# A change to a kernel

A Trainium2 kernel in Tile. Each change is traced through the code before it is run; then its result is given, and at the end why.

## The inputs

From the reference program:

~~~python
D_MODEL = 1024
BATCH = 1
SEQ = 512
DEPTH = 1
ATTN_HEADS = 8
HEAD_DIM = 64
ATTN_WIDTH = ATTN_HEADS * HEAD_DIM
LRU_WIDTH = D_MODEL - ATTN_WIDTH
LRU_BLOCKS = 8
LRU_BLOCK_DIM = LRU_WIDTH // LRU_BLOCKS
MIX_WIDTH = ATTN_WIDTH + LRU_WIDTH
IN_WIDTH = 4 * ATTN_WIDTH + 2 * LRU_WIDTH
MOBA_BLOCK = 256
MOBA_TOPK = 3
QUERY_CHUNK = 8
CONV_WIDTH = 4
LRU_C = 8.0
ROPE_THETA = 10000.0
EPS = 1e-6
kernel_name = "hymba_moba_rglru_block"
_drawn_inputs = setup_inputs
def setup_inputs(seed: int = 0) -> dict:
    key = jax.random.key(seed)
    ks = jax.random.split(key, 20)
    f32 = jnp.float32
    nrm = lambda k, shape, s: jax.random.normal(k, shape, f32) * s
    u = jax.random.uniform(ks[13], (DEPTH, LRU_WIDTH), f32, 0.9, 0.999)
    a0 = u ** (1.0 / LRU_C)
    lru_lambda = jnp.log(a0) - jnp.log1p(-a0)
    return {
        "x": nrm(ks[0], (BATCH, SEQ, D_MODEL), 1.0),
        "c": nrm(ks[1], (BATCH, D_MODEL), 1.0),
        "w_mod": nrm(ks[2], (DEPTH, D_MODEL, 3 * D_MODEL), 0.5 * D_MODEL ** -0.5),
        "b_mod": nrm(ks[3], (DEPTH, 3 * D_MODEL), 0.01),
        "norm_gain": 1.0 + nrm(ks[4], (DEPTH, D_MODEL), 0.02),
        "w_in": nrm(ks[5], (DEPTH, D_MODEL, IN_WIDTH), D_MODEL ** -0.5),
        "conv_w": nrm(ks[6], (DEPTH, CONV_WIDTH, LRU_WIDTH), CONV_WIDTH ** -0.5),
        "conv_b": nrm(ks[7], (DEPTH, LRU_WIDTH), 0.01),
        "w_rgate": nrm(ks[8], (DEPTH, LRU_BLOCKS, LRU_BLOCK_DIM, LRU_BLOCK_DIM), LRU_BLOCK_DIM ** -0.5),
        "b_rgate": nrm(ks[9], (DEPTH, LRU_BLOCKS, LRU_BLOCK_DIM), 0.01),
        "w_igate": nrm(ks[10], (DEPTH, LRU_BLOCKS, LRU_BLOCK_DIM, LRU_BLOCK_DIM), LRU_BLOCK_DIM ** -0.5),
        "b_igate": nrm(ks[11], (DEPTH, LRU_BLOCKS, LRU_BLOCK_DIM), 0.01),
        "lru_lambda": lru_lambda,
        "attn_out_gain": 1.0 + nrm(ks[14], (DEPTH, ATTN_WIDTH), 0.02),
        "lru_out_gain": 1.0 + nrm(ks[15], (DEPTH, LRU_WIDTH), 0.02),
        "w_out": nrm(ks[16], (DEPTH, MIX_WIDTH, D_MODEL), MIX_WIDTH ** -0.5),
        "final_gain": 1.0 + nrm(ks[17], (D_MODEL,), 0.02),
    }
def setup_inputs(seed=0):
    import zlib
    import numpy as np
    out = dict(_drawn_inputs(seed))
    spreads = {}
    factors = {'b_mod': 6.109,
     'norm_gain': 8.0,
     'conv_b': 8.0,
     'w_rgate': 2.699,
     'b_rgate': 64.0,
     'b_igate': 64.0,
     'attn_out_gain': 34.192,
     'lru_out_gain': 32.214,
     'final_gain': 8.583}
    for name, (base, spread) in spreads.items():
        noise = np.random.default_rng([zlib.crc32(name.encode()), seed]).standard_normal(out[name].shape)
        drawn = base * np.exp(spread * noise) if base else spread * noise
        out[name] = __import__('jax').numpy.asarray(drawn.astype(out[name].dtype))
    for name, factor in factors.items():
        out[name] = (out[name] * factor).astype(out[name].dtype)
    return out
~~~

## The kernel

This version passes the check below. Parts that the changes do not touch are left out, as marked.

~~~python
from contextlib import ExitStack
import concourse.bass as bass
import concourse.tile as tile
from concourse import mybir
from concourse._compat import with_exitstack
F32 = mybir.dt.float32
F32R = mybir.dt.float32r
AF = mybir.ActivationFunctionType
OP = mybir.AluOpType
PSUM = bass.MemoryType.PSUM
S = 512
D = 1024
NT = S // 128
ND = D // 128
EPS = 1e-6
BIG = 3.0e38
LRU_C = 8.0
NFIRST = 7
CB0, CB1 = 6.5, 1.5
MOVE = 3.4
V_GAIN, V_SHIFT, V_SCALE, V_GATE = 0, 8, 16, 24
V_CW, V_CB, V_BR, V_BI, V_LAM, V_AG, V_LG = 32, 48, 52, 56, 60, 64, 68
V_C = 72
NV = 80
UNITS = ["a0", "v0", "v1", "v2", "v3", "a1", "k2", "q2", "k3", "q3", "a2", "a3", "x3", "l0", "l1", "l2", "l3"]
SHUF = [(i + 16) % 32 for i in range(32)]
class Buf:
    def __init__(self, pool, shape, dt=F32, name="b", kind=None):
        self.pool, self.shape, self.dt, self.name, self.kind = pool, shape, dt, name, kind
        self.tile, self.writer, self.readers, self.users, self.end = None, None, [], 0, 0.0
    def __getitem__(self, key):
        return self.tile[key]
class Op:
    def __init__(self, eng, cost, fn, r, w, due, table, lat, after, alt):
        self.eng, self.cost, self.fn, self.r, self.w = eng, cost, fn, r, w
        self.due, self.table, self.lat, self.after = due, table, lat, after
        self.ways = {eng: (cost, fn)}
        if alt:
            self.ways[alt[0]] = alt[1:]
        self.deps, self.outs, self.left = [], [], 0
    def ready(self, eng, own):
        return max([self.after] + [d.end + (own if d.eng == eng else d.lat) for d in self.deps])
class Plan:
    WINDOW = {"t2": 9.15, "t4": 14.0, "t8": 20.57, "ps": 5.33}
    LOAD_TABLE = 1.283
    SELF = {"PE": 0.0, "V": 0.11, "A": 0.05, "G": 0.13, "SP": 0.0}
    def __init__(self, slots, limits):
        self.ops, self.slots, self.limits = [], slots, limits
    def op(self, eng, cost, fn, r=(), w=(), due=None, table=None, lat=0.25, after=0.0, alt=None):
        o = Op(eng, cost, fn, list(r), list(w), due, table, lat, after, alt)
        deps = set()
        for b in o.r:
            if b.writer is not None:
                deps.add(b.writer)
        for b in o.w:
            if b.writer is not None:
                deps.add(b.writer)
            deps.update(b.readers)
        for b in o.r:
            b.readers.append(o)
        for b in o.w:
            b.writer, b.readers = o, []
        for b in set(o.r) | set(o.w):
            b.users += 1
        deps.discard(o)
        o.deps = list(deps)
        for d in deps:
            d.outs.append(o)
        o.left = len(deps)
        self.ops.append(o)
        return o
    def emit(self, make):
        for o in reversed(self.ops):
            t = 1e9 if o.due is None else o.due
            for c in o.outs:
                t = min(t, c.due - o.cost - o.lat - (0.6 if c.eng == "PE" and o.eng != "PE" else 0.0))
            o.due = t
        free, table, now = {"SP": 1.65}, "silu", 0.0
        heap = {p: [0.0] * n for p, n in self.slots.items()}
        count = {k: 0 for k in self.limits}
        avail = {}
        for n, o in enumerate(self.ops):
            o.n = n
            if not o.left:
                for e in o.ways:
                    avail.setdefault(e, []).append(o)
        todo = len(self.ops)
        while todo:
            best = None
            for eng, ops in avail.items():
                cands = []
                for o in ops:
                    t = max(free.get(eng, 0.6), o.ready(eng, self.SELF[eng]))
                    new = [b for b in o.w if b.tile is None and b.pool in heap]
                    ok = True
                    need = {}
                    for b in new:
                        h = heap[b.pool]
                        k = need[b.pool] = need.get(b.pool, 0) + 1
                        if len(h) < k or (b.kind and count[b.kind] >= self.limits[b.kind]):
                            ok = False
                            break
                        t = max(t, h[k - 1], o.due - self.WINDOW[b.pool])
                    if ok:
                        cands.append((t, o))
                if not cands:
                    continue
                first = min(t for t, _ in cands)
                t, o = min(((t, o) for t, o in cands if t <= first + 0.12),
                           key=lambda c: (c[1].due + (4.1 if c[1].table and c[1].table != table else 0.0), c[1].n))
                if best is None or t < best[0]:
                    best = (t, o, eng)
            if best is None:
                raise RuntimeError("no instruction can be placed: " + str({
                    e: [(o.due, [b.name for b in o.w]) for o in ops[:4]] for e, ops in avail.items()}))
            t, o, o.eng = best
            o.cost, o.fn = o.ways[o.eng]
            now = max(now, t)
            for b in o.w:
                if b.tile is None:
                    if b.pool in heap:
                        heap[b.pool].sort()
                        heap[b.pool].pop(0)
                        if b.kind:
                            count[b.kind] += 1
                    b.tile = make(b)
            end = t + o.cost
            if o.table and o.table != table:
                end += self.LOAD_TABLE
                table = o.table
            o.fn()
            free[o.eng] = o.end = end
            for e in o.ways:
                avail[e].remove(o)
            for b in set(o.r) | set(o.w):
                b.users -= 1
                b.end = max(b.end, end)
                if not b.users and b.pool in heap:
                    heap[b.pool].append(b.end + (0.2 if b.pool == 'ps' else 0.2))
                    heap[b.pool].sort()
                    if b.kind:
                        count[b.kind] -= 1
            for c in o.outs:
                c.left -= 1
                if not c.left:
                    for e in c.ways:
                        avail.setdefault(e, []).append(c)
            todo -= 1
        return now
@with_exitstack
def tile_hymba_block(ctx: ExitStack, tc: tile.TileContext, x, wss, wgt, win0, wv, winr,
                     wo, wg, vecs, fgain, consts, out):
    nc = tc.nc
    V, A, G, PE, SP = nc.vector, nc.scalar, nc.gpsimd, nc.tensor, nc.sync
    N2, N4, N8 = 41, 21, 3
    pools = {
        "fix": ctx.enter_context(tc.tile_pool(name="fix", bufs=1)),
        "t2": ctx.enter_context(tc.tile_pool(name="t2", bufs=N2)),
        "t4": ctx.enter_context(tc.tile_pool(name="t4", bufs=N4)),
        "t8": ctx.enter_context(tc.tile_pool(name="t8", bufs=N8)),
        "ps": ctx.enter_context(tc.tile_pool(name="ps", bufs=8, space=PSUM)),
        "c": ctx.enter_context(tc.tile_pool(name="c", bufs=40)),
    }
    ctx.enter_context(tc.manual_schedule())
    def make(b):
        if b.pool == "fix":
            return pools["fix"].tile(b.shape, b.dt, name=b.name)
        return pools[b.pool].tile(b.shape, b.dt, name=b.name, tag=b.pool)
    plan = Plan({"t2": N2, "t4": N4, "t8": N8, "ps": 8, "c": 40}, {"side": 6})
    plan.WINDOW = dict(plan.WINDOW, c=1e9)
    op = plan.op
    def t2(name, dt=F32):
        return Buf("t2", [128, 512], dt, name)
    def t4(name, dt=F32, shape=(128, 1024)):
        return Buf("t4", list(shape), dt, name)
    def bank(name, kind=None):
        return Buf("ps", [128, 512], F32, name, kind)
    def col(name):
        return Buf("c", [128, 2], F32, name)
    def fix(name, shape, dt=F32):
        return Buf("fix", list(shape), dt, name)
    def dv(n, ptr=0):
        return 0.075 + n / 960.0 + 0.06 * ptr
    def dv2(n, ptr=0):
        return 0.14 + n / 1920.0 + 0.06 * ptr
    def ac(n, ptr=0, acc=0):
        return 0.09 + n / 1200.0 + 0.1 * ptr + 0.1 * acc
    def acp(n, ptr=0, acc=0):
        return ac(n, ptr, acc) - 0.039
    def copy(n, dst, src, r, w, due=None, psum=False, after=0.0):
        op("A", acp(n) if psum else ac(n), lambda: A.copy(dst(), src()), r, w, due, after=after,
           alt=("V", dv(n) if psum else dv2(n), lambda: V.tensor_copy(dst(), src())))
    def pe(n, passes=1):
        return passes * n / 2250.0
    def load(dst, src, due, view=None, kb=512, after=0.0):
        op("SP", kb / (290.0 if due < -88 else 390.0), lambda: SP.dma_start(dst[:] if view is None else view(dst), src), [], [dst], due, lat=1.1, after=after)
    def mm3(ps, lh, ll, rh, rl, start, stop):
        PE.matmul(ps, lh, rh, start=start, stop=False)
        PE.matmul(ps, lh, rl, start=False, stop=False)
        PE.matmul(ps, ll, rh, start=False, stop=stop)
    def split(src, new, name, n, due=None, scale=None, behind=()):
        hi, lo = new(name + "h", F32R), new(name + "l", F32R)
        if scale is None:
            copy(n, lambda: hi[:], lambda: src[:], [src, *behind], [hi], due)
            op("V", dv(n), lambda: V.tensor_sub(lo[:], src[:], hi[:].bitcast(F32)), [src, hi], [lo], due)
        else:
            op("A", ac(n), lambda: A.activation(hi[:], src[:], AF.Copy, scale=scale), [src], [hi], due)
            op("V", dv(n), lambda: V.scalar_tensor_tensor(lo[:], src[:], scale, hi[:].bitcast(F32),
                                                          op0=OP.mult, op1=OP.subtract), [src, hi], [lo], due)
        return hi, lo
    def like(t):
        return lambda name, dt: t4(name, dt, t.shape)
    def t_first(d):
        return 15.0 + 4.79 * d
    T_REST, STEP = 53.6, 0.94
    def t_step(n):
        return T_REST + STEP * n
    T_OUT = t_step(8 * len(UNITS))
    xt = [t4(f"x{t}") for t in range(NT)]
    vec, ident, cst = fix("vec", [128, NV]), fix("ident", [128, 128]), fix("cst", [128, 1536])
    load(vec, vecs, -100, kb=72)
    load(xt[0], x[0:128, :], -99)
    load(xt[1], x[128:256, :], -97)
    load(ident, consts[:, 1536:1664], -98, kb=64)
    load(xt[2], x[256:384, :], -96)
    load(xt[3], x[384:512, :], -95)
    ws, w0 = {}, {}
    for d in range(ND):
        if d == 0:
            ws[d] = [[t2(f"ws0{j}{n}") for n in range(2)] for j in range(2)]
            for j in (1, 0):
                for n in range(2):
                    load(ws[d][j][n], wss[d][:, j, n * 512:(n + 1) * 512], -93 - j + 0.2 * n, kb=256)
        elif d < 4:
            ws[d] = [t4(f"ws{d}{j}") for j in range(2)]
            for j in (1, 0):
                load(ws[d][j], wss[d][:, j], -90 + 3 * (d - 1) - j)
        else:
            b = Buf("t8", [128, 2, 1024], F32, f"ws{d}")
            load(b, wss[d], t_first(d) - 9, kb=1024)
            ws[d] = [b, b]
        w0[d] = t4(f"w0_{d}", F32, (128, 128 * NFIRST))
        load(w0[d], win0[d], t_first(d) - 8.9 if d >= 4 else -92 + 3 * d, kb=448)
    load(cst, consts[:, 0:1536], t_first(8) - 7, kb=768)
    epsc, ones, junk, ccol = fix("epsc", [128, 1]), fix("ones", [128, 1]), fix("junk", [128, 1]), fix("ccol", [128, ND])
    op("V", 0.1, lambda: V.memset(epsc[:], EPS), [], [epsc], 0)
    op("V", 0.1, lambda: V.memset(ones[:], 1.0), [], [ones], 0)
    op("A", 0.1, lambda: A.activation(ccol[:], vec[:, V_C:V_C + ND], AF.Silu), [vec], [ccol], -5, "silu")
    op("A", 0.1, lambda: A.activation(junk[:], epsc[:], AF.Sqrt), [epsc, ccol], [junk], -4, "sqrt")
    cb = t4("cb")
    for half in range(2):
        ps = bank("cp")
        s = slice(half * 512, (half + 1) * 512)
        def spread(ps=ps, half=half):
            for j in range(4):
                PE.transpose(ps[:, j * 128:(j + 1) * 128], ccol[:, half * 4 + j:half * 4 + j + 1].to_broadcast([128, 128]),
                             ident[:])
        op("PE", 0.85, spread, [ccol, ident], [ps], 2)
        copy(512, lambda s=s: cb[:, s], lambda ps=ps: ps[:], [ps], [cb], CB0 + CB1 * half, True)
    scr = [t4("scr0"), t4("scr1")]
    xps = [bank(f"xp{d}") for d in range(ND - 1)]
    for t in range(NT):
        ss = col("ss")
        if t < 1:
            op("V", dv(1024), lambda t=t, ss=ss: V.scalar_tensor_tensor(
                scr[0][:], xt[t][:], 1.0, xt[t][:], op0=OP.mult, op1=OP.mult, accum_out=ss[:, 0:1]),
               [xt[t]], [scr[0], ss], 4 + t)
        else:
            op("A", ac(1024, 0, 1), lambda t=t, ss=ss: A.activation(
                scr[1][:], xt[t][:], AF.Square, accum_out=ss[:, 0:1]), [xt[t]], [scr[1], ss], 4 + t, after=0.0)
        op("A", 0.2, lambda ss=ss: A.activation(ss[:, 1:2], ss[:, 0:1], AF.Sqrt, bias=epsc[:], scale=1.0 / D),
           [ss, epsc], [ss], 4 + t, "sqrt")
        op("V", 0.1, lambda ss=ss: V.reciprocal(ss[:, 0:1], ss[:, 1:2]), [ss], [ss], 4 + t)
        if t == NT - 1:
            op("A", ac(1024, 1), lambda t=t, ss=ss: A.activation(xt[t][:], xt[t][:], AF.Copy, scale=ss[:, 0:1]),
               [ss, xt[t]], [xt[t]], 4 + t)
        else:
            op("V", dv2(1024, 1), lambda t=t, ss=ss: V.tensor_scalar(xt[t][:], xt[t][:], ss[:, 0:1], None, op0=OP.mult),
               [ss, xt[t]], [xt[t]], 4 + t)
        for d in range(ND - 1):
            op("PE", 0.2, lambda t=t, d=d: PE.transpose(xps[d][:, t * 128:(t + 1) * 128], xt[t][:, d * 128:(d + 1) * 128],
                                                        ident[:]), [xt[t], ident], [xps[d]], 5 + t + 1.0 * d)
    h = [t2(f"h{d}") for d in range(ND)]
    hh = [t2(f"h{d}h", F32R) for d in range(ND)]
    hl = [t2(f"h{d}l", F32R) for d in range(ND)]
    acc = [bank(f"acc{j}") for j in range(NFIRST)]
    op("V", 0.1, lambda: V.tensor_scalar(vec[:, V_SCALE:V_SCALE + ND], vec[:, V_SCALE:V_SCALE + ND], 1.0, None,
                                         op0=OP.add), [vec], [vec], -3)
    gcols = []
    def part(d, j):
        return ws[d][j][:, j] if d >= 4 else ws[d][j][:]
    for d in range(ND):
        sc = col("sc") if d else fix("sc0", [128, 4])
        g = col("g")
        gcols.append(g)
        for j in (1, 0):
            if d == 0:
                for n in range(2):
                    op("V", dv(512), lambda j=j, n=n, sc=sc: V.scalar_tensor_tensor(
                        ws[0][j][n][:], ws[0][j][n][:], 1.0, cb[:, n * 512:(n + 1) * 512], op0=OP.mult, op1=OP.mult,
                        accum_out=sc[:, 2 * n + j:2 * n + j + 1]), [ws[0][j][n], cb], [ws[0][j][n], sc])
                op("V", 0.07, lambda j=j, sc=sc: V.tensor_add(sc[:, j:j + 1], sc[:, j:j + 1], sc[:, 2 + j:3 + j]), [sc], [sc])
                continue
            op("V", dv(1024), lambda d=d, j=j, sc=sc: V.scalar_tensor_tensor(
                part(d, j), part(d, j), 1.0, cb[:], op0=OP.mult, op1=OP.mult, accum_out=sc[:, j:j + 1]),
               [ws[d][j], cb], [ws[d][j], sc], None, after=13.12 if d == 1 else 0.0)
        op("V", 0.2, lambda d=d, sc=sc, g=g: V.tensor_scalar(
            g[:, 1:2], sc[:, 1:2], vec[:, V_SCALE + d:V_SCALE + d + 1], vec[:, V_GAIN + d:V_GAIN + d + 1],
            op0=OP.add, op1=OP.mult), [sc, vec], [g])
        op("V", 0.1, lambda d=d, sc=sc, g=g: V.tensor_add(
            g[:, 0:1], sc[:, 0:1], vec[:, V_SHIFT + d:V_SHIFT + d + 1]), [sc, vec], [g])
    for d in range(ND):
        g = gcols[d]
        src = xps[0] if d == 0 else h[d]
        if 0 < d < ND - 1:
            copy(512, lambda d=d: h[d][:], lambda d=d: xps[d][:], [xps[d]], [h[d]], t_first(0) + 0.4 * d, True,
                 after=t_first(0) - 0.2 if d > 1 else 0.0)
        elif d == ND - 1:
            xp = bank("xp7")
            def tr7(xp=xp):
                for t in range(NT):
                    PE.transpose(xp[:, t * 128:(t + 1) * 128], xt[t][:, D - 128:], ident[:])
            op("PE", 0.5, tr7, xt + [ident], [xp], t_first(3))
            copy(512, lambda: h[ND - 1][:], lambda xp=xp: xp[:], [xp], [h[ND - 1]], psum=True)
        for o in (hh[d], h[d]):
            op("A", ac(512, 2), lambda o=o, src=src, g=g: A.activation(
                o[:], src[:], AF.Identity, bias=g[:, 0:1], scale=g[:, 1:2]), [src, g], [o])
        op("V", dv(512), lambda d=d: V.tensor_sub(hl[d][:], h[d][:], hh[d][:].bitcast(F32)),
           [h[d], hh[d]], [hl[d]])
        wh, wl = split(w0[d], like(w0[d]), f"w0{d}", 128 * NFIRST, behind=[] if d else [g])
        for n, (a, b) in enumerate(((wh, hh[d]), (wl, hh[d]), (wh, hl[d]))):
            for j in range(NFIRST):
                op("PE", pe(512), lambda a=a, b=b, j=j, first=(d == 0 and n == 0), last=(d == ND - 1 and n == 2):
                   PE.matmul(acc[j][:], a[:, j * 128:(j + 1) * 128], b[:], start=first, stop=last),
                   [a, b], [acc[j]], t_first(d) + 0.62 * n + 0.21 * j)
    sp8, spt = fix("sp8", [128, 3, 4]), fix("spt", [128, 4, 4])
    lam = lambda: vec[:, V_LAM:V_LAM + 4]
    e_, s_, p_, q_ = (lambda i=i: spt[:, i] for i in range(4))
    def sp(eng, fn, due=None, table=None):
        op(eng, 0.2 if eng == "G" else 0.1, fn, [vec, spt], [spt], T_REST + 10, table, after=T_REST - 4)
    sp("G", lambda: G.tensor_scalar(p_(), lam(), -1.0, None, op0=OP.mult), t_first(3))
    sp("V", lambda: V.tensor_tensor(q_(), p_(), lam(), op=OP.min), t_first(4))
    sp("A", lambda: A.activation(e_(), q_(), AF.Exp), T_REST + 4, "exp")
    sp("G", lambda: G.tensor_scalar(s_(), e_(), 2.0, None, op0=OP.add))
    sp("V", lambda: V.reciprocal(s_(), s_()))
    sp("G", lambda: G.tensor_tensor(s_(), s_(), e_(), op=OP.mult))
    sp("G", lambda: G.tensor_tensor(q_(), s_(), s_(), op=OP.mult))
    sp("G", lambda: G.tensor_scalar(e_(), q_(), 1.0 / 17, 1.0 / 15, op0=OP.mult, op1=OP.add))
    for n in (13, 11, 9, 7, 5, 3, 1):
        sp("G", lambda: G.tensor_tensor(e_(), e_(), q_(), op=OP.mult))
        sp("G", lambda n=n: G.tensor_scalar(e_(), e_(), 1.0 / n, None, op0=OP.add))
    sp("G", lambda: G.tensor_tensor(e_(), e_(), s_(), op=OP.mult))
    sp("G", lambda: G.tensor_scalar(p_(), p_(), 0.0, None, op0=OP.max))
    sp("G", lambda: G.tensor_scalar(e_(), e_(), 2.0, None, op0=OP.mult))
    sp("G", lambda: G.tensor_tensor(s_(), e_(), p_(), op=OP.add))
    for i, k in enumerate((LRU_C, -LRU_C, -2 * LRU_C)):
        op("G", 0.19, lambda i=i, k=k: G.tensor_scalar(sp8[:, i], s_(), k, None, op0=OP.mult), [spt], [sp8], T_REST + 20)
    QK = {}
    def rope(ps, name, scale, due):
        sh, a = t2("sh"), t2("ra")
        op("V", dv(512), lambda: V.stream_shuffle(sh[:], ps[:], SHUF), [ps], [sh], due)
        op("V", dv(512), lambda: V.tensor_mul(a[:], ps[:], cst[:, 0:512]), [ps, cst], [a], due + 0.1)
        op("V", dv(512), lambda: V.tensor_mul(sh[:], sh[:], cst[:, 512:1024]), [sh, cst], [sh], due + 0.8)
        op("V", dv(512), lambda: V.tensor_add(a[:], a[:], sh[:]), [a, sh], [a])
        hl = parts(a, name, scale)
        QK[name] = stack(hl, name) if name[0] == "q" else (stack(hl, name + "h", 0), stack(hl, name + "l", 1))
    def parts(src, name, scale=None):
        hl = t4(f"{name}hl", F32R, (128, 2, 512))
        sc = 1.0 if scale is None else scale
        op("A", ac(512), lambda: A.activation(hl[:, 0], src[:], AF.Copy, scale=sc), [src], [hl],
           alt=("V", dv2(512, 1), lambda: V.tensor_scalar(hl[:, 0], src[:], sc, None, op0=OP.mult)))
        op("V", dv(512, 1), lambda: V.scalar_tensor_tensor(hl[:, 1], src[:], sc, hl[:, 0].bitcast(F32),
                                                           op0=OP.mult, op1=OP.subtract), [src, hl], [hl])
        return hl
    def stack(hl, name, part=None):
        st = t4(f"{name}s", F32R, (128, 2, 512))
        for s in range(2):
            def move(s=s):
                rows = hl[64 * s:64 * s + 64].bitcast(F32)
                if part is not None:
                    rows = rows[:, part:part + 1].to_broadcast([64, 2, 512])
                SP.dma_start(st[:, s].bitcast(F32), rows)
            op("SP", 0.74, move, [hl], [st], None, lat=MOVE)
        return st
    XC, REC, wgs = {}, {}, {}
    def conv(ps, ch, due, gate_due):
        xl, xc = t2("xl"), t2("xc")
        copy(512, lambda: xl[:], lambda: ps[:], [ps], [xl], due, True)
        w = lambda k: vec[:, V_CW + 4 * ch + k:V_CW + 4 * ch + k + 1]
        op("A", ac(512, 2), lambda: A.activation(xc[:], xl[:], AF.Identity, bias=vec[:, V_CB + ch:V_CB + ch + 1],
                                                 scale=w(3)), [xl, vec], [xc])
        for k in (2, 1, 0):
            s = 3 - k
            op("V", dv(512, 1), lambda k=k, s=s: V.scalar_tensor_tensor(
                xc[:, s:], xl[:, :S - s], w(k), xc[:, s:], op0=OP.mult, op1=OP.add), [xl, xc, vec], [xc])
        hi, lo = split(xc, t2, f"xc{ch}", 512)
        ri = []
        for j, base in ((0, V_BR), (1, V_BI)):
# ... lines 399 to 406 left out
        op("V", dv(512), lambda: V.tensor_mul(i[:], i[:], xc[:]), [i, xc], [i], gate_due + 8)
# ... lines 408 to 414 left out
        op("V", dv(512), lambda: V.scalar_tensor_tensor(th[:], e2[:], 1.0, th[:], op0=OP.add, op1=OP.mult),
           [e2, th], [th], gate_due + 15)
        REC[ch] = (r, i, th)
    def recur(ch, due):
        a, i, th = REC[ch]
        op("A", ac(512), lambda: A.activation(th[:], th[:], AF.Sqrt), [th], [th], due, "sqrt")
        op("V", dv(512), lambda: V.tensor_mul(i[:], i[:], th[:]), [i, th], [i], due + 3)
        op("V", dv(1024), lambda: V.tensor_tensor_scan(th[:], a[:], i[:], 0.0, op0=OP.mult, op1=OP.add),
           [a, i, th], [th], due + 4)
        REC[ch] = th
    gcol, grow = fix("gcol", [128, 8]), fix("grow", [128, 1024])
    def gate_col(j, due):
        w = t4("wgt")
        load(w, wgt[j], due - 6)
        op("V", dv(1024), lambda: V.scalar_tensor_tensor(w[:], w[:], 1.0, cb[:], op0=OP.mult, op1=OP.mult,
                                                         accum_out=gcol[:, j:j + 1]), [w, cb], [w, gcol], due)
        op("V", 0.1, lambda: V.tensor_add(gcol[:, j:j + 1], gcol[:, j:j + 1], vec[:, V_GATE + j:V_GATE + j + 1]),
           [gcol, vec], [gcol], due)
    def gate_row(half, due):
        ps = bank("gr", "side")
        def tr():
            for j in range(4):
                PE.transpose(ps[:, j * 128:(j + 1) * 128],
                             gcol[:, half * 4 + j:half * 4 + j + 1].to_broadcast([128, 128]), ident[:])
        op("PE", 0.5, tr, [gcol, ident], [ps], due)
        copy(512, lambda: grow[:, half * 512:(half + 1) * 512], lambda: ps[:], [ps], [grow], None, True)
    PT, Y, sqsum = {}, {}, {}
    ATT, SZ = {}, {}
# ... lines 443 to 447 left out
        ps = [bank("sc", "side") for _ in range(2)]
        def scores():
            for s in range(2):
                for part in range(2):
                    PE.matmul(ps[s][:, :n], q[:, s, m], ks[part][:, s, :n], start=part == 0, stop=part == 1)
# ... lines 453 to 456 left out
            op("V", dv(n) + 0.085, lambda s=s, z=z: V.tensor_tensor_reduce(
                out=z[:, :n], in0=ps[s][:, :n], in1=cst[:, 1536 - n:1536], op0=OP.add, op1=OP.min, scale=1.0, scalar=BIG,
                accum_out=mn[s][:, 0:1]), [ps[s], cst], [z, mn[s]])
# ... lines 460 to 467 left out
            op("V", dv2(n, 1), lambda s=s, z=z: V.tensor_scalar(z[:, :n], z[:, :n], rs[:, s:s + 1], None, op0=OP.mult),
               [z, rs], [z], alt=("A", ac(n, 1), lambda s=s, z=z: A.activation(
                   z[:, :n], z[:, :n], AF.Copy, scale=rs[:, s:s + 1])))
# ... lines 471 to 474 left out
            def av():
                for k in range(4):
                    for s in range(2):
                        PE.matmul(ps2[64 * s:64 * s + 64, k * 128:], vt[k][:, (2 * p + s) * 64:(2 * p + s + 1) * 64],
                                  pts[s][:, k, k * 128:], start=(k == 0), stop=(k == 3))
            op("PE", 2.2, av, pts + vt, [ps2], due + 7.62)
            ATT[p] = ps2
    def transposed(z, pt, i, n, m, due):
        tp = bank("tp", "side")
        def tr():
            for k in range(i + 1):
                PE.transpose(tp[:, k * 128:(k + 1) * 128], z[:, k * 128:(k + 1) * 128], ident[:])
        op("PE", 0.111 * (i + 1), tr, [z, ident], [tp], due + 5.71)
        copy(n, lambda: pt[:, 0:i + 1, m], lambda: tp[:, :n].rearrange("p (k q) -> p k q", q=128), [tp], [pt], None, True)
    def branch_out(br, p, src, sz, due):
        sq, y = t2("sq"), t2("y")
        op("A", ac(512), lambda: A.activation(sq[:], src[:], AF.Square), [src], [sq], due,
           alt=("V", dv(512), lambda: V.tensor_mul(sq[:], src[:], src[:])) if br == "l" else None)
# ... lines 493 to 496 left out
            op("V", dv(512), lambda: V.tensor_add(acc_[:], acc_[:], sq[:]), [acc_, sq], [acc_], due + 6)
        base = (V_AG if br == "a" else V_LG) + p
        op("V", dv(512, 1), lambda: V.scalar_tensor_tensor(
            y[:], src[:], vec[:, base:base + 1], sz[:], op0=OP.mult, op1=OP.mult), [src, vec, sz], [y], due)
        Y[br, p] = split(y, t2, f"y{br}{p}", 512, due + 0.57)
    def silu(ps, due):
        z = t2("sz")
        op("A", acp(512), lambda: A.activation(z[:], ps[:], AF.Silu), [ps], [z], due, "silu")
        return z
# ... lines 506 to 510 left out
        t0 = t_step(8 * u)
        ps = bank("pj")
# ... lines 513 to 553 left out
    done = 0
    def attend_until(t):
        nonlocal done
        while done < 16 and t_att[done] < t and f"q{att[done][0]}" in QK:
            attend(*att[done], t_att[done])
            p = att[done][0]
            if p in ATT and p in SZ and ("a", p) not in Y:
                branch_out("a", p, ATT[p], SZ[p], t_att[done] + 11)
            done += 1
    for u, name in enumerate(UNITS):
        kind, idx = name[0], int(name[1])
        t1 = t_step(8 * (u + 1))
        ps = unit(u)
# ... lines 567 to 582 left out
    load(fg, bass.AP(tensor=fgain.tensor, offset=fgain.offset, ap=[[0, 128], [1, D]]), T_OUT)
# ... lines 584 to 587 left out
    def branch_rms(br, due):
        ps, r = bank("ss"), fix(f"rb{br}", [128, 4])
        def dots():
            for t in range(NT):
                PE.matmul(ps[:, t:t + 1], sqsum[br][:, t * 128:(t + 1) * 128], ones[:], start=True, stop=True)
        op("PE", 0.9, dots, [sqsum[br], ones], [ps], due)
        op("A", 0.2, lambda: A.activation(r[:], ps[:, 0:4], AF.Sqrt, bias=epsc[:], scale=1.0 / 512), [ps, epsc], [r],
           None, "sqrt")
        op("V", 0.1, lambda: V.reciprocal(r[:], r[:]), [r], [r])
        rb[br] = r
# ... lines 598 to 600 left out
    for g in range(4):
        br, half = "al"[g // 2], g % 2
        s = slice(half * 512, (half + 1) * 512)
        t0 = T_OUT + g * 10.4
# ... lines 605 to 610 left out
            op("V", dv(1024), lambda w=w, s=s: V.tensor_mul(
                w[:], w[:], grow[:, None, s].to_broadcast([128, 2, 512])), [w, grow], [w], t0 - 7 + 2 * j)
            wos.append(split(w, like(w), f"wo{g}{j}", 1024, t0 - 5 + 2 * j))
        for t in range(NT):
            m = slice(t * 128, (t + 1) * 128)
            cuts = (0, 256, 512) if g == 3 and t == NT - 1 else (0, 512)
            for n, (lo, up) in enumerate(zip(cuts, cuts[1:])):
# ... lines 618 to 627 left out
                op("V", dv(w, 1), lambda t=t, ps=ps, c0=c0, c1=c1, br=br: V.scalar_tensor_tensor(
                    res[t][:, c0:c1], ps[:, :c1 - c0], rb[br][:, t:t + 1], res[t][:, c0:c1], op0=OP.mult, op1=OP.add),
                   [ps, rb[br], res[t]] + ([ssq[t - 1]] if n else []), [res[t]], t1)
# ... lines 631 to 634 left out
                    op("V", dv(w, 1), lambda t=t, c0=c0, c1=c1, o=o, q=q: V.scalar_tensor_tensor(
                        o[:, :c1 - c0], res[t][:, c0:c1], 1.0, res[t][:, c0:c1], op0=OP.mult, op1=OP.mult,
                        accum_out=ssq[t][:, q:q + 1]), [res[t]], [ssq[t], o], t1 + 0.2)
# ... lines 638 to 641 left out
                    op("V", 0.1, lambda t=t: V.tensor_scalar(
                        ssq[t][:, 0:1], ssq[t][:, 0:1], 1.0 / D, EPS, op0=OP.mult, op1=OP.add), [ssq[t]], [ssq[t]], t1 + 4)
                    op("V", dv(512), lambda t=t: V.tensor_mul(outa[t][:], res[t][:, 0:512], fg[:, 0:512]),
                       [res[t], fg], [outa[t]], t1 + 5)
                elif c1 < D:
                    op("V", 0.1, lambda t=t, q=q: V.scalar_tensor_tensor(
                        ssq[t][:, 0:1], ssq[t][:, q:q + 1], 1.0 / D, ssq[t][:, 0:1], op0=OP.mult, op1=OP.add),
                       [ssq[t]], [ssq[t]], t1 + 0.6)
                else:
# ... lines 651 to 656 left out
                    for e in range(0, 512, step):
# ... lines 658 to 661 left out
                        op("V", dv(step, 1), lambda t=t, sa=sa, sb=sb: V.scalar_tensor_tensor(
                            outb[t][:, sa], res[t][:, sb], ssq[t][:, 3:4], fg[:, sb], op0=OP.mult, op1=OP.mult),
                           [res[t], ssq[t], fg], [outb[t]], t1 + 1.5)
                        if t == NT - 1 and e:
                            op("A", 0.1, lambda t=t, sa=sa: A.dma_start(out[t * 128:(t + 1) * 128, sa], outa[t][:, sa]),
                               [outa[t]], [], t1 + 2)
                        else:
                            op("SP", step / 700, lambda t=t, sa=sa: SP.dma_start(
                                out[t * 128:(t + 1) * 128, sa], outa[t][:, sa]), [outa[t]], [], t1 + 2)
                        op("SP", step / 700, lambda t=t, sa=sa, sb=sb: SP.dma_start(
                            out[t * 128:(t + 1) * 128, sb], outb[t][:, sa]), [outb[t]], [], t1 + 2)
    plan.emit(make)
def _columns():
    half = [list(range(0, 16)) + list(range(32, 48)), list(range(16, 32)) + list(range(48, 64))]
    head = half[0] + half[1]
    qk = lambda base, p: [base + (2 * p + s) * 64 + j for s in range(2) for j in head]
    blk = lambda base, j: list(range(base + j * 128, base + (j + 1) * 128))
    q = [qk(0, p) for p in range(4)]
    k = [qk(512, p) for p in range(4)]
    za = [blk(1536, j) for j in range(4)]
    xl = [blk(2048, j) for j in range(4)]
    zl = [blk(2560, j) for j in range(4)]
    first = q[0] + k[0] + q[1] + k[1] + xl[0] + xl[1] + xl[2]
    by = dict(k2=k[2], q2=q[2], k3=k[3], q3=q[3], x3=xl[3], **{f"a{j}": za[j] for j in range(4)},
              **{f"l{j}": zl[j] for j in range(4)})
    rest = [by[n] for n in UNITS if n[0] != "v"]
    return head, first, rest
def kernel(**inputs):
    import numpy as np
    import concourse.bacc as _bacc
    from concourse.bass_utils import run_bass_kernel_spmd as _run
    c_ = np.ascontiguousarray
    f = np.float32
    w = {n: np.asarray(a) for n, a in inputs.items()}
    head, first, rest = _columns()
    w_mod = w["w_mod"][0].T.reshape(3, 8, 128, 1024)
    wss = c_(np.stack([w_mod[0], w_mod[1]], axis=2))
    w_in = w["w_in"][0]
    wv = c_(w_in[:, 1024:1536].reshape(4, 2, 128, 512).transpose(0, 2, 1, 3))
    winr = np.stack([w_in[:, cols].reshape(8, 128, 128).transpose(1, 0, 2) for cols in rest])
    wg = np.zeros((128, 8, 128), f)
    for ch in range(4):
        for j, name in enumerate(("w_rgate", "w_igate")):
            for s in range(2):
                b = slice(64 * s, 64 * s + 64)
                wg[b, 2 * ch + j, b] = w[name][0, 2 * ch + s]
    rows = [w["norm_gain"].reshape(8, 128), w["b_mod"].reshape(24, 128),
            w["conv_w"][0].reshape(4, 4, 128).transpose(1, 0, 2).reshape(16, 128),
            w["conv_b"].reshape(4, 128), w["b_rgate"].reshape(4, 128), w["b_igate"].reshape(4, 128),
            w["lru_lambda"].reshape(4, 128), w["attn_out_gain"].reshape(4, 128),
            w["lru_out_gain"].reshape(4, 128), w["c"].reshape(8, 128)]
    vecs = c_(np.concatenate(rows).T)
    pos = np.arange(S, dtype=np.float64)
    inv = 10000.0 ** (-np.arange(0, 64, 2) / 64)
    ang = pos[None, :] * inv[:, None]
    ch = np.array(head * 2)
    sign = np.where(ch < 32, f(-1), f(1))[:, None]
    tab = np.zeros((128, 1664), f)
    tab[:, 0:512] = np.cos(ang)[ch % 32]
    tab[:, 512:1024] = np.sin(ang)[ch % 32] * sign
    tri = np.arange(128)
    tab[:, 1408:1536] = np.where(tri[None, :] > tri[:, None], f(BIG), f(0))
    tab[:, 1536:1664] = np.eye(128, dtype=f)
    arrays = dict(
        x=c_(w["x"][0]), wss=wss, wgt=c_(w_mod[2]),
        win0=c_(w_in[:, first].reshape(8, 128, 128 * NFIRST)), wv=wv, winr=c_(winr),
        wo=c_(w["w_out"][0].reshape(2, 2, 2, 128, 2, 512).transpose(0, 4, 1, 3, 2, 5).reshape(8, 128, 2, 512)), wg=wg, vecs=vecs,
        fgain=c_(w["final_gain"].reshape(1, 1024)), consts=tab)
    nc = _bacc.Bacc("TRN2", target_bir_lowering=False, num_devices=1)
    ins, args = {}, []
    for n, a in arrays.items():
        ins[f"in_{n}_dram"] = a
        args.append(nc.dram_tensor(f"in_{n}_dram", a.shape, mybir.dt.from_np(a.dtype), kind="ExternalInput").ap())
    args.append(nc.dram_tensor("out_0_dram", (S, D), F32, kind="ExternalOutput").ap())
    with tile.TileContext(nc) as tc:
        tile_hymba_block(tc, *args)
    r = _run(nc, [ins], core_ids=[0])
    return r.results[0]["out_0_dram"].reshape(1, S, D)
~~~

## The check

Each version is built for the chip and then run in the instruction-level simulator with its race detector on. The run must end, and the outputs must be finite and agree with the reference within bounds. A version can fail by a data race, a semaphore race, a deadlock, NaN or inf, wrong values, a read of memory that it has not written, or a refusal by the build. The simulator fills memory that was never written with NaN and refuses most reads of bytes that still belong to an earlier tile. Tile gives a tile its slot at its first write; tiles of one tag take their slots in the order in which the code first writes them, while other ready work may be reordered; a deadlock over slots is found when the kernel is built.

## Change 1, to the kernel above

~~~diff
--- before.py
+++ after.py
@@ -5,6 +5,7 @@
 from concourse._compat import with_exitstack
 F32 = mybir.dt.float32
 F32R = mybir.dt.float32r
+BF16 = mybir.dt.bfloat16
 AF = mybir.ActivationFunctionType
 OP = mybir.AluOpType
 PSUM = bass.MemoryType.PSUM
@@ -16,7 +17,7 @@
 BIG = 3.0e38
 LRU_C = 8.0
 NFIRST = 7
-CB0, CB1 = 6.5, 1.5
+NWARM = 34
 MOVE = 3.4
 V_GAIN, V_SHIFT, V_SCALE, V_GATE = 0, 8, 16, 24
 V_CW, V_CB, V_BR, V_BI, V_LAM, V_AG, V_LG = 32, 48, 52, 56, 60, 64, 68
@@ -75,7 +76,7 @@
             for c in o.outs:
                 t = min(t, c.due - o.cost - o.lat - (0.6 if c.eng == "PE" and o.eng != "PE" else 0.0))
             o.due = t
-        free, table, now = {"SP": 1.65}, "silu", 0.0
+        free, table, now = {"SP": 1.15}, None, 0.0
         heap = {p: [0.0] * n for p, n in self.slots.items()}
         count = {k: 0 for k in self.limits}
         avail = {}
@@ -117,7 +118,7 @@
             o.cost, o.fn = o.ways[o.eng]
             now = max(now, t)
             for b in o.w:
-                if b.tile is None:
+                if b.tile is None and b.pool != "view":
                     if b.pool in heap:
                         heap[b.pool].sort()
                         heap[b.pool].pop(0)
@@ -192,8 +193,8 @@
            alt=("V", dv(n) if psum else dv2(n), lambda: V.tensor_copy(dst(), src())))
     def pe(n, passes=1):
         return passes * n / 2250.0
-    def load(dst, src, due, view=None, kb=512, after=0.0):
-        op("SP", kb / (290.0 if due < -88 else 390.0), lambda: SP.dma_start(dst[:] if view is None else view(dst), src), [], [dst], due, lat=1.1, after=after)
+    def load(dst, src, due, kb=512, queue=SP):
+        op("SP", kb / 390.0, lambda: queue.dma_start(dst[:], src), [], [dst], due, lat=1.1)
     def mm3(ps, lh, ll, rh, rl, start, stop):
         PE.matmul(ps, lh, rh, start=start, stop=False)
         PE.matmul(ps, lh, rl, start=False, stop=False)
@@ -211,41 +212,45 @@
     def like(t):
         return lambda name, dt: t4(name, dt, t.shape)
     def t_first(d):
-        return 15.0 + 4.79 * d
-    T_REST, STEP = 53.6, 0.94
+        return T_FIRST + 4.79 * d
+    T_FIRST, T_REST, STEP = 11.6, 50.0, 0.94
     def t_step(n):
         return T_REST + STEP * n
     T_OUT = t_step(8 * len(UNITS))
     xt = [t4(f"x{t}") for t in range(NT)]
     vec, ident, cst = fix("vec", [128, NV]), fix("ident", [128, 128]), fix("cst", [128, 1536])
-    load(vec, vecs, -100, kb=72)
+    load(vec, vecs, -100, kb=40)
     load(xt[0], x[0:128, :], -99)
-    load(xt[1], x[128:256, :], -97)
-    load(ident, consts[:, 1536:1664], -98, kb=64)
-    load(xt[2], x[256:384, :], -96)
-    load(xt[3], x[384:512, :], -95)
+    load(xt[1], x[128:256, :], -98, queue=A)
     ws, w0 = {}, {}
     for d in range(ND):
-        if d == 0:
-            ws[d] = [[t2(f"ws0{j}{n}") for n in range(2)] for j in range(2)]
-            for j in (1, 0):
-                for n in range(2):
-                    load(ws[d][j][n], wss[d][:, j, n * 512:(n + 1) * 512], -93 - j + 0.2 * n, kb=256)
-        elif d < 4:
+        w0[d] = t4(f"w0_{d}", F32, (128, 128 * NFIRST))
+        if d < 4:
             ws[d] = [t4(f"ws{d}{j}") for j in range(2)]
             for j in (1, 0):
-                load(ws[d][j], wss[d][:, j], -90 + 3 * (d - 1) - j)
+                load(ws[d][j], wss[d][:, j], -90 + 3 * (d - 1) - j if d else -97 + (1 - j))
         else:
             b = Buf("t8", [128, 2, 1024], F32, f"ws{d}")
             load(b, wss[d], t_first(d) - 9, kb=1024)
             ws[d] = [b, b]
-        w0[d] = t4(f"w0_{d}", F32, (128, 128 * NFIRST))
-        load(w0[d], win0[d], t_first(d) - 8.9 if d >= 4 else -92 + 3 * d, kb=448)
+        load(w0[d], win0[d], t_first(d) - 8.9 if d >= 4 else -92 + 3 * d if d else -95, kb=448)
+        if d == 0:
+            for t in (2, 3):
+                load(xt[t], x[t * 128:(t + 1) * 128, :], -96 + t)
     load(cst, consts[:, 0:1536], t_first(8) - 7, kb=768)
+    op("G", 0.3, lambda: G.memset(ident[:], 1.0), [], [ident], -10)
+    op("G", 0.6, lambda: G.affine_select(out=ident[:], in_=ident[:], compare_op=OP.is_equal, fill=0.0, base=0,
+                                         pattern=[[-1, 128]], channel_multiplier=1), [ident], [ident], -10)
+    warm, spare = t2("warm", BF16), bank("spare")
+    op("V", 0.3, lambda: V.memset(warm[:], 1.0), [], [warm], -10)
+    for n in range(NWARM):
+        op("PE", 0.32 if n < 11 else 0.235, lambda: PE.matmul(spare[:], warm[:, 0:128], warm[:], start=True, stop=True),
+           [warm], [spare], 5.3 + 0.28 * n, lat=0.0)
     epsc, ones, junk, ccol = fix("epsc", [128, 1]), fix("ones", [128, 1]), fix("junk", [128, 1]), fix("ccol", [128, ND])
-    op("V", 0.1, lambda: V.memset(epsc[:], EPS), [], [epsc], 0)
+    op("V", 0.1, lambda: V.memset(epsc[:], EPS), [], [epsc], -20)
     op("V", 0.1, lambda: V.memset(ones[:], 1.0), [], [ones], 0)
-    op("A", 0.1, lambda: A.activation(ccol[:], vec[:, V_C:V_C + ND], AF.Silu), [vec], [ccol], -5, "silu")
+    op("A", 0.1, lambda: A.activation(junk[:], epsc[:], AF.Silu), [epsc], [junk], -6, "silu")
+    op("A", 0.1, lambda: A.activation(ccol[:], vec[:, V_C:V_C + ND], AF.Silu), [vec, junk], [ccol], -5, "silu")
     op("A", 0.1, lambda: A.activation(junk[:], epsc[:], AF.Sqrt), [epsc, ccol], [junk], -4, "sqrt")
     cb = t4("cb")
     for half in range(2):
@@ -255,84 +260,80 @@
             for j in range(4):
                 PE.transpose(ps[:, j * 128:(j + 1) * 128], ccol[:, half * 4 + j:half * 4 + j + 1].to_broadcast([128, 128]),
                              ident[:])
-        op("PE", 0.85, spread, [ccol, ident], [ps], 2)
-        copy(512, lambda s=s: cb[:, s], lambda ps=ps: ps[:], [ps], [cb], CB0 + CB1 * half, True)
+        op("PE", 0.6, spread, [ccol, ident], [ps], 2)
+        copy(512, lambda s=s: cb[:, s], lambda ps=ps: ps[:], [ps], [cb], 4.5 + 0.5 * half, True)
+    xs = [Buf("t2", [128, 128], F32, f"xs{t}") for t in range(NT)]
+    xdue = (5.5, 6.5, 11.0, 12.5)
     scr = [t4("scr0"), t4("scr1")]
-    xps = [bank(f"xp{d}") for d in range(ND - 1)]
     for t in range(NT):
-        ss = col("ss")
-        if t < 1:
-            op("V", dv(1024), lambda t=t, ss=ss: V.scalar_tensor_tensor(
-                scr[0][:], xt[t][:], 1.0, xt[t][:], op0=OP.mult, op1=OP.mult, accum_out=ss[:, 0:1]),
-               [xt[t]], [scr[0], ss], 4 + t)
-        else:
-            op("A", ac(1024, 0, 1), lambda t=t, ss=ss: A.activation(
-                scr[1][:], xt[t][:], AF.Square, accum_out=ss[:, 0:1]), [xt[t]], [scr[1], ss], 4 + t, after=0.0)
+        ss, due = col("ss"), xdue[t]
+        op("A", ac(1024, 0, 1), lambda t=t, ss=ss: A.activation(
+            scr[t % 2][:], xt[t][:], AF.Square, accum_out=ss[:, 0:1]), [xt[t]], [scr[t % 2], ss], due,
+           alt=("V", dv(1024), lambda t=t, ss=ss: V.scalar_tensor_tensor(
+               scr[t % 2][:], xt[t][:], 1.0, xt[t][:], op0=OP.mult, op1=OP.mult, accum_out=ss[:, 0:1])) if t else None)
         op("A", 0.2, lambda ss=ss: A.activation(ss[:, 1:2], ss[:, 0:1], AF.Sqrt, bias=epsc[:], scale=1.0 / D),
-           [ss, epsc], [ss], 4 + t, "sqrt")
-        op("V", 0.1, lambda ss=ss: V.reciprocal(ss[:, 0:1], ss[:, 1:2]), [ss], [ss], 4 + t)
-        if t == NT - 1:
-            op("A", ac(1024, 1), lambda t=t, ss=ss: A.activation(xt[t][:], xt[t][:], AF.Copy, scale=ss[:, 0:1]),
-               [ss, xt[t]], [xt[t]], 4 + t)
-        else:
-            op("V", dv2(1024, 1), lambda t=t, ss=ss: V.tensor_scalar(xt[t][:], xt[t][:], ss[:, 0:1], None, op0=OP.mult),
-               [ss, xt[t]], [xt[t]], 4 + t)
-        for d in range(ND - 1):
-            op("PE", 0.2, lambda t=t, d=d: PE.transpose(xps[d][:, t * 128:(t + 1) * 128], xt[t][:, d * 128:(d + 1) * 128],
-                                                        ident[:]), [xt[t], ident], [xps[d]], 5 + t + 1.0 * d)
+           [ss, epsc], [ss], due + 0.2, "sqrt")
+        op("V", 0.1, lambda ss=ss: V.reciprocal(ss[:, 0:1], ss[:, 1:2]), [ss], [ss], due + 0.3)
+        for dst, cut, late in ((xs[t], slice(0, 128), 0.4), (xt[t], slice(128, D), 2.5)):
+            o = (lambda d_, c_: d_[:] if d_ in xs else d_[:, c_])
+            n = cut.stop - cut.start
+            op("A", ac(n, 1), lambda t=t, ss=ss, dst=dst, cut=cut, o=o: A.activation(
+                o(dst, cut), xt[t][:, cut], AF.Copy, scale=ss[:, 0:1]), [ss, xt[t]], [dst], due + late,
+               alt=("V", dv2(n, 1), lambda t=t, ss=ss, dst=dst, cut=cut, o=o: V.tensor_scalar(
+                   o(dst, cut), xt[t][:, cut], ss[:, 0:1], None, op0=OP.mult)))
     h = [t2(f"h{d}") for d in range(ND)]
     hh = [t2(f"h{d}h", F32R) for d in range(ND)]
     hl = [t2(f"h{d}l", F32R) for d in range(ND)]
     acc = [bank(f"acc{j}") for j in range(NFIRST)]
     op("V", 0.1, lambda: V.tensor_scalar(vec[:, V_SCALE:V_SCALE + ND], vec[:, V_SCALE:V_SCALE + ND], 1.0, None,
                                          op0=OP.add), [vec], [vec], -3)
-    gcols = []
     def part(d, j):
         return ws[d][j][:, j] if d >= 4 else ws[d][j][:]
-    for d in range(ND):
-        sc = col("sc") if d else fix("sc0", [128, 4])
-        g = col("g")
-        gcols.append(g)
+    def gain(d):
+        sc, g = col("sc"), col("g")
         for j in (1, 0):
-            if d == 0:
-                for n in range(2):
-                    op("V", dv(512), lambda j=j, n=n, sc=sc: V.scalar_tensor_tensor(
-                        ws[0][j][n][:], ws[0][j][n][:], 1.0, cb[:, n * 512:(n + 1) * 512], op0=OP.mult, op1=OP.mult,
-                        accum_out=sc[:, 2 * n + j:2 * n + j + 1]), [ws[0][j][n], cb], [ws[0][j][n], sc])
-                op("V", 0.07, lambda j=j, sc=sc: V.tensor_add(sc[:, j:j + 1], sc[:, j:j + 1], sc[:, 2 + j:3 + j]), [sc], [sc])
-                continue
-            op("V", dv(1024), lambda d=d, j=j, sc=sc: V.scalar_tensor_tensor(
+            op("V", dv(1024), lambda j=j: V.scalar_tensor_tensor(
                 part(d, j), part(d, j), 1.0, cb[:], op0=OP.mult, op1=OP.mult, accum_out=sc[:, j:j + 1]),
-               [ws[d][j], cb], [ws[d][j], sc], None, after=13.12 if d == 1 else 0.0)
-        op("V", 0.2, lambda d=d, sc=sc, g=g: V.tensor_scalar(
+               [ws[d][j], cb], [ws[d][j], sc])
+        op("V", 0.2, lambda: V.tensor_scalar(
             g[:, 1:2], sc[:, 1:2], vec[:, V_SCALE + d:V_SCALE + d + 1], vec[:, V_GAIN + d:V_GAIN + d + 1],
             op0=OP.add, op1=OP.mult), [sc, vec], [g])
-        op("V", 0.1, lambda d=d, sc=sc, g=g: V.tensor_add(
-            g[:, 0:1], sc[:, 0:1], vec[:, V_SHIFT + d:V_SHIFT + d + 1]), [sc, vec], [g])
-    for d in range(ND):
-        g = gcols[d]
-        src = xps[0] if d == 0 else h[d]
-        if 0 < d < ND - 1:
-            copy(512, lambda d=d: h[d][:], lambda d=d: xps[d][:], [xps[d]], [h[d]], t_first(0) + 0.4 * d, True,
-                 after=t_first(0) - 0.2 if d > 1 else 0.0)
-        elif d == ND - 1:
-            xp = bank("xp7")
-            def tr7(xp=xp):
-                for t in range(NT):
-                    PE.transpose(xp[:, t * 128:(t + 1) * 128], xt[t][:, D - 128:], ident[:])
-            op("PE", 0.5, tr7, xt + [ident], [xp], t_first(3))
-            copy(512, lambda: h[ND - 1][:], lambda xp=xp: xp[:], [xp], [h[ND - 1]], psum=True)
+        op("V", 0.1, lambda: V.tensor_add(g[:, 0:1], sc[:, 0:1], vec[:, V_SHIFT + d:V_SHIFT + d + 1]), [sc, vec], [g])
+        return g
+    def rows_turned(d, t0, t1):
+        xp = bank(f"xp{d}")
+        def turn():
+            for t in range(t0, t1):
+                PE.transpose(xp[:, t * 128:(t + 1) * 128], xs[t][:] if d == 0 else xt[t][:, d * 128:(d + 1) * 128], ident[:])
+        op("PE", 0.11 * (t1 - t0), turn, (xs if d == 0 else xt)[t0:t1] + [ident], [xp], t_first(d) - 1.3 + (0 if t1 == NT else -2))
+        return xp
+    def modulated(d, xp, g, c, done):
+        n = c.stop - c.start
         for o in (hh[d], h[d]):
-            op("A", ac(512, 2), lambda o=o, src=src, g=g: A.activation(
-                o[:], src[:], AF.Identity, bias=g[:, 0:1], scale=g[:, 1:2]), [src, g], [o])
-        op("V", dv(512), lambda d=d: V.tensor_sub(hl[d][:], h[d][:], hh[d][:].bitcast(F32)),
-           [h[d], hh[d]], [hl[d]])
-        wh, wl = split(w0[d], like(w0[d]), f"w0{d}", 128 * NFIRST, behind=[] if d else [g])
-        for n, (a, b) in enumerate(((wh, hh[d]), (wl, hh[d]), (wh, hl[d]))):
+            op("A", acp(n, 2), lambda o=o: A.activation(
+                o[:, c], xp[:, c], AF.Identity, bias=g[:, 0:1], scale=g[:, 1:2]), [xp, g], [o] + [b for b in done[:1] if o is hh[d] and b is not o])
+        op("V", dv(n), lambda: V.tensor_sub(hl[d][:, c], h[d][:, c], hh[d][:, c].bitcast(F32)),
+           [h[d], done[0]], [hl[d]] + [b for b in done[1:] if b is not hl[d]])
+    def accumulate(d, w, hp, c, due):
+        n = (c.stop - c.start) / 512
+        for i, (a, b, k) in enumerate(((0, 0, hh), (1, 0, hh), (0, 1, hl))):
             for j in range(NFIRST):
-                op("PE", pe(512), lambda a=a, b=b, j=j, first=(d == 0 and n == 0), last=(d == ND - 1 and n == 2):
-                   PE.matmul(acc[j][:], a[:, j * 128:(j + 1) * 128], b[:], start=first, stop=last),
-                   [a, b], [acc[j]], t_first(d) + 0.62 * n + 0.21 * j)
+                op("PE", pe(512 * n), lambda a=a, k=k, j=j, first=(d == 0 and i == 0 and c.start == 0), last=(d == ND - 1 and i == 2):
+                   PE.matmul(acc[j][:, c], w[a][:, j * 128:(j + 1) * 128], k[d][:, c], start=first, stop=last),
+                   [w[a], hp[b]], [acc[j]], due + (0.62 * i + 0.21 * j) * n)
+    g = gain(0)
+    w = split(w0[0], like(w0[0]), "w00", 128 * NFIRST)
+    for half in range(2):
+        c = slice(256 * half, 256 * half + 256)
+        xp = rows_turned(0, 2 * half, 2 * half + 2)
+        done = [Buf("view", None), Buf("view", None)]
+        modulated(0, xp, g, c, done)
+        accumulate(0, w, done, c, t_first(0) - 1.4 + 3.8 * half)
+    for d in range(1, ND):
+        g, xp = gain(d), rows_turned(d, 0, NT)
+        modulated(d, xp, g, slice(0, 512), (hh[d], hl[d]))
+        w = split(w0[d], like(w0[d]), f"w0{d}", 128 * NFIRST)
+        accumulate(d, w, (hh[d], hl[d]), slice(0, 512), t_first(d))
     sp8, spt = fix("sp8", [128, 3, 4]), fix("spt", [128, 4, 4])
     lam = lambda: vec[:, V_LAM:V_LAM + 4]
     e_, s_, p_, q_ = (lambda i=i: spt[:, i] for i in range(4))
@@ -716,12 +717,11 @@
     ang = pos[None, :] * inv[:, None]
     ch = np.array(head * 2)
     sign = np.where(ch < 32, f(-1), f(1))[:, None]
-    tab = np.zeros((128, 1664), f)
+    tab = np.zeros((128, 1536), f)
     tab[:, 0:512] = np.cos(ang)[ch % 32]
     tab[:, 512:1024] = np.sin(ang)[ch % 32] * sign
     tri = np.arange(128)
     tab[:, 1408:1536] = np.where(tri[None, :] > tri[:, None], f(BIG), f(0))
-    tab[:, 1536:1664] = np.eye(128, dtype=f)
     arrays = dict(
         x=c_(w["x"][0]), wss=wss, wgt=c_(w_mod[2]),
         win0=c_(w_in[:, first].reshape(8, 128, 128 * NFIRST)), wv=wv, winr=c_(winr),
~~~

### Trace

1. The hunks, in order.
 - Constants: `BF16` and `NWARM = 34` come in; `CB0, CB1` go.
 - `emit`: `free` starts at 1.15, `table` at None, and pool `"view"` gets no tile.
 - `load` loses `view` and `after` and gains `queue`.
 - `t_first` and `T_REST` move earlier.
 - Loads: `ident` is no longer loaded, `xt[1]` goes on the ACT queue, and `ws[0]` becomes two `t4` tiles.
 - `ident` is now built on GpSimd; `warm` (t2, bf16) and `spare` (one bank) feed 34 matmuls.
 - `junk` gets an early Silu.
 - Row statistics: `xs[t]` (t2, [128,128]) holds columns 0:128, and `xt[t]` is scaled in place at 128:1024.
 - `gain`, `rows_turned`, `modulated` and `accumulate` replace the old loop; d=0 runs in two halves of 256 columns.
 - `tab` shrinks to 1536 columns.

2. Names. `CB0` and `CB1` are read only in the cb copy, which now uses `4.5 + 0.5 * half`. `T_FIRST` is assigned on the line after `t_first` is defined and before its first call. The printed callers `load(w, wgt[j], due - 6)` and the `fg` load fit the new signature. Calls in left-out lines are not printed and are not judged.

3. Identity. `G.memset(ident[:], 1.0)` is followed by `affine_select` with `pattern=[[-1, 128]], channel_multiplier=1, base=0`. The value is p − j; `is_equal` keeps 1.0 on the diagonal, and the fill is 0. Partition 0 keeps column 0, partition 64 column 64, partition 127 column 127. The target is SBUF, so the rule that GpSimd cannot reach PSUM is not touched. Both ops write `ident`, and each transpose op that uses it lists it as read. `consts[:, 0:1536]` covers the new table exactly.

4. Warm-up. `warm` is set to 1.0 by VectorE before the first matmul (`[warm]` is read). The output is [128,512] fp32, one 2 KiB bank, with K=128 and M=128. All 34 are start/stop on `spare` and nobody reads it. Its last user returns the bank to the heap; those ops depend only on `warm`, so they can always be placed.

5. First rows. For t=0, `Square` writes `scr[0]` and `ss`, Sqrt writes `ss[:,1]`, and reciprocal writes `ss[:,0]`. Then `xs[0][:]` takes `xt[0][:, 0:128]`, and `xt[0][:,128:1024]` is scaled in place. Is column block 0 of `xt` ever used unscaled? `rows_turned` uses `xs[t]` for d == 0 and `xt[t][:, d*128:...]` from d=1 at column 128 to d=7 ending at 1024. Every block read is scaled. The lambda `o` tests `d_ in xs`; `Buf` has no equality method, so this is identity, and `dst`, `cut` and `o` are bound as defaults.

6. Transposes of d=0. Half 0 takes t 0 and 1 into columns 0:256 of its own `xp0`, and `modulated` reads `xp[:, 0:256]`. Half 1 takes t 2 and 3 into 256:512 of a second bank and reads `c = 256:512`. No unwritten PSUM column is read. For d≥1 all four are written and 512 columns are read.

7. View buffers. In half 0 the Identity op for `hh[0]` writes `[hh[0], done[0]]`, and the subtraction reads `[h[0], done[0]]` and writes `[hl[0], done[1]]`. `accumulate` reads `hp[0]` or `hp[1]`, which are these views, while the instruction itself reads `hh[0][:, c]` or `hl[0][:, c]`. Each half makes new views, so every matmul is planned after the write of its own half. In `emit` the view has no tile, and `b.pool in heap` is false for it. For d≥1, `done[0]` is `hh[d]` itself and the comprehension drops the duplicate.

8. Can the planner release `hh[0]` too early, since the matmuls count on the view? After half 1's write, only users outside this block keep `users` above zero. `unit` is partly left out, so those users are not visible. Early t2 demand can be counted without them: 1 warm + 4 xs + 24 for h, hh and hl = 29, under 41 slots. Handing two slots back early cannot exhaust the pool before the d=0 matmuls, which come at the start of the accumulation. The new accounting gives no slot cycle there.

9. Accumulation bits. For bank j, half 0, i=0: `start=True` on columns 0:256. The Trainium skill's page on PSUM says such a matmul clears the bits of the whole 2 KiB bank on the quadrants written. Here M=128, so all four. Half 1, i=0 has `start=False` on 256:512, whose bits are clear, so it overwrites; i=1 and i=2 add. Then d=1 to 7 add on all 512 columns, whose bits are all set. Could half 1 run before half 0? Both list `[acc[j]]` as written, so the plan chains them, and the TensorE page says matmuls start and complete in program order. A second `start=True`, which would clear half 0's bits, is excluded by `c.start == 0`. Stale values in 256:512 are therefore never added.

10. Split products: (a,b) = (0,0), (1,0), (0,1) with k = hh, hh, hl give wh·hh, wl·hh, wh·hl, as before. Shapes are [128,128] by [128,256] into 256 columns. The closures in `gain`, `modulated` and `accumulate` sit on function arguments, and the loop variables `j`, `a`, `k` and `o` are defaults.

11. Banks. Seven `acc` plus one leaves a single bank for each `xp`. An `xp` needs only rows, `ident`, a gain and t2 slots to be drained by ScalarE, never an `acc` result, so holding all `acc` causes no cycle. `spare` and both `cp` banks drain independently.

12. t4 slots: 4 x + 8 ws + w0_0 to w0_3 + cb + 2 scr + the two parts of w00 = 21 exactly. A further w0 load might crowd these, but the planner places by time and the loads are paced near 1.3 µs each. cb needs only `vec`, `ident` and banks, and the ws tiles drain once cb exists. The pool sizes are unchanged, and ws0's former t2 tiles are gone.

13. The early Silu on `junk` reads `epsc`, written by VectorE; `ccol` lists `junk` only for ordering. `xt[1]` on ACT is a plain load, and its readers name `xt[1]`. Both are closed by buffer dependencies.

14. Weighing. The riskiest new access is half 1's `start=False` write into `acc[j][:, 256:512]`; it is closed by `first=(d == 0 and i == 0 and c.start == 0)` and the common `[acc[j]]` write list. The view accounting is the second risk, held by the 29-of-41 count. No fault was met in the printed lines, so the forecast is a pass.

Verdict before the run: it passes the check (chance of passing: 80 in 100).

### Result

The version passed the check.

## Why change 1 passed

A near version read memory that it had not written, or went out of bounds:

~~~text
RuntimeError: Attempt to read data for sbuf tensor sc_157 (id: 26) accessed memory that's uninitialized
~~~

From that version to this one:

~~~diff
--- before.py
+++ after.py
@@ -246,5 +246,5 @@
     for n in range(NWARM):
         op("PE", 0.32 if n < 11 else 0.235, lambda: PE.matmul(spare[:], warm[:, 0:128], warm[:], start=True, stop=True),
-           [warm], [spare], 8.0 + 0.05 * n)
+           [warm], [spare], 5.3 + 0.28 * n, lat=0.0)
     epsc, ones, junk, ccol = fix("epsc", [128, 1]), fix("ones", [128, 1]), fix("junk", [128, 1]), fix("ccol", [128, ND])
     op("V", 0.1, lambda: V.memset(epsc[:], EPS), [], [epsc], -20)
@@ -293,5 +293,5 @@
         sc, g = col("sc"), col("g")
         for j in (1, 0):
-            op("V", dv(1024), lambda: V.scalar_tensor_tensor(
+            op("V", dv(1024), lambda j=j: V.scalar_tensor_tensor(
                 part(d, j), part(d, j), 1.0, cb[:], op0=OP.mult, op1=OP.mult, accum_out=sc[:, j:j + 1]),
                [ws[d][j], cb], [ws[d][j], sc])
@@ -312,12 +312,12 @@
         for o in (hh[d], h[d]):
             op("A", acp(n, 2), lambda o=o: A.activation(
-                o[:, c], xp[:, c], AF.Identity, bias=g[:, 0:1], scale=g[:, 1:2]), [xp, g], [o] + ([done[0]] if o is hh[d] else []))
+                o[:, c], xp[:, c], AF.Identity, bias=g[:, 0:1], scale=g[:, 1:2]), [xp, g], [o] + [b for b in done[:1] if o is hh[d] and b is not o])
         op("V", dv(n), lambda: V.tensor_sub(hl[d][:, c], h[d][:, c], hh[d][:, c].bitcast(F32)),
-           [h[d], done[0]], [hl[d], done[1]])
+           [h[d], done[0]], [hl[d]] + [b for b in done[1:] if b is not hl[d]])
     def accumulate(d, w, hp, c, due):
         n = (c.stop - c.start) / 512
         for i, (a, b, k) in enumerate(((0, 0, hh), (1, 0, hh), (0, 1, hl))):
             for j in range(NFIRST):
-                op("PE", pe(512 * n), lambda a=a, k=k, j=j, first=(d == 0 and i == 0), last=(d == ND - 1 and i == 2):
+                op("PE", pe(512 * n), lambda a=a, k=k, j=j, first=(d == 0 and i == 0 and c.start == 0), last=(d == ND - 1 and i == 2):
                    PE.matmul(acc[j][:, c], w[a][:, j * 128:(j + 1) * 128], k[d][:, c], start=first, stop=last),
                    [w[a], hp[b]], [acc[j]], due + (0.62 * i + 0.21 * j) * n)
~~~

The easiest break is in `gain`. The planner stores lambdas and runs them later in `emit`, after the loop `for j in (1, 0):` has left `j` at 0. The passing line `lambda j=j: V.scalar_tensor_tensor(` fixes `j` per trip, so the first op accumulates into `sc[:, 1:2]` and the second into `sc[:, 0:1]`. The next `tensor_scalar` reads `sc[:, 1:2]`.

The near version had a plain `lambda:`. Both ops then ran with `j` = 0, both wrote `sc[:, 0:1]`, and column 1 stayed unwritten. The message names uninitialized data of sbuf tensor `sc_157`; it does not name the reading instruction, which is likely that `tensor_scalar`. The planner's lists name only the whole `sc`, so ordering could not reveal the missing column. The deciding rule is Python's late binding of loop variables, from the code, together with the checker's refusal of unwritten bytes, from the message.

The other weak point is `first=(d == 0 and i == 0 and c.start == 0)`. The Trainium skill's PSUM page says a starting matmul clears the written bits of the whole bank. A second start for columns 256:512 would make d=1 overwrite columns 0:256 and lose their d=0 sum (not run alone).

On a chip. No chip run of this version is shown, and a pass in the simulator leaves that open.

The trace in hindsight. The forecast was right. Step 9 decided the accumulation and holds; step 10 closed the near fault only in the clause that the loop variables "are defaults", without tracing `sc[:, 1:2]`.

Step 4, "depend only on `warm`, so they can always be placed": the first also needs a free `ps` slot for `spare`.

Step 12, "cb needs only `vec`, `ident` and banks": it also needs `ccol` and a t4 slot, since `cb = t4("cb")`. Its listed demand, 4 + 8 + 4 + 1 + 2 + 2, is indeed 21, so the pass, not the argument about paced loads, settles that slot doubt. Step 8's 1 + 4 + 24 = 29 recounts; other users of `hh[0]` rest partly on left-out `unit` lines, as that step says.

To carry over. When a change moves deferred instruction lambdas into new loops, check that every loop variable used inside is bound at definition, and that each column of a small accumulator tile read later is written by some trip.
